# A change to a kernel

A Trainium2 kernel in raw Bass. Each change is traced through the code before it is run; then its result is given, and at the end why.

## The inputs

From the reference program:

~~~python
D_MODEL = 1024
BATCH = 1
SEQ = 512
DEPTH = 1
DEC_BATCH = 8
DEC_SEQ = 4
PAST_LEN = 4096
PAGE_SIZE = 128
HEAD_DIM = 64
NSA_HEADS = 8
NSA_KV_GROUPS = 2
NSA_REP = NSA_HEADS // NSA_KV_GROUPS
NSA_N_BRANCH = 3
CMP_BLOCK = 32
CMP_STRIDE = 16
CMP_SPAN = CMP_BLOCK // CMP_STRIDE
CMP_HIDDEN = 128
SEL_BLOCK = 64
N_SEL = 16
NSA_WINDOW = 512
BLOCKS_PER_PAGE = PAGE_SIZE // SEL_BLOCK
DIL_CONFIGS = ((128, 1), (512, 4), (2048, 16))
N_DIL_GROUPS = 3
DIL_HEADS = 8
SGU_CHUNK = 128
SGU_GROUPS = 8
SGU_WIDTH = SGU_GROUPS * HEAD_DIM
D_FF = 4 * D_MODEL
N_BRANCHES = 3
NSA_Q_W = NSA_HEADS * HEAD_DIM
NSA_KV_W = NSA_KV_GROUPS * HEAD_DIM
DIL_W = DIL_HEADS * HEAD_DIM
COL_SPLITS = (NSA_Q_W, 2 * NSA_N_BRANCH * NSA_KV_W, NSA_N_BRANCH * NSA_HEADS, 3 * N_DIL_GROUPS * DIL_W, 2 * SGU_WIDTH, N_BRANCHES * D_MODEL)
D_IN = sum(COL_SPLITS)
SPLIT_POINTS = tuple(int(c) for c in np.cumsum(COL_SPLITS)[:-1])
BLOCK_Q = 128
SEL_Q_BLOCK = 32
FORCED_SCORE = 1e4
RMS_EPS = 1e-6
~~~

The reference program's inputs, by name, type and shape:

~~~text
x_prompt: float32 [1, 512, 1024]
x_sample: float32 [8, 4, 1024]
cache_cmp_kv: float32 [320, 1, 128, 2, 2, 64]
cache_sel_kv: float32 [320, 1, 128, 2, 2, 64]
cache_win_kv: float32 [8, 1, 512, 2, 2, 64]
cache_dil1_kv: float32 [8, 1, 128, 2, 8, 64]
cache_dil2_kv: float32 [8, 1, 512, 2, 8, 64]
cache_dil3_kv: float32 [8, 1, 2048, 2, 8, 64]
page_table: int32 [8, 32]
norm_mix_g: float32 [1, 1024]
w_in: float32 [1, 1024, 10008]
cmp_pe: float32 [1, 2, 32, 64]
cmp_w1: float32 [1, 2, 2048, 128]
cmp_b1: float32 [1, 2, 128]
cmp_w2: float32 [1, 2, 128, 64]
sgu_ln_g: float32 [1, 512]
sgu_ln_b: float32 [1, 512]
sgu_w: float32 [1, 8, 128, 128]
sgu_b: float32 [1, 8, 128]
w_branch_a: float32 [1, 512, 1024]
w_branch_b: float32 [1, 512, 1024]
w_branch_c: float32 [1, 512, 1024]
w_out: float32 [1, 1024, 1024]
norm_mlp_g: float32 [1, 1024]
w_up: float32 [1, 1024, 4096]
w_down: float32 [1, 4096, 1024]
norm_final_g: float32 [1024]
~~~

## The kernel

This version passes the check below. Parts that the changes do not touch are left out, as marked.

~~~python
from contextlib import ExitStack
import numpy as np
import concourse.bass as bass
from concourse import mybir
F32 = mybir.dt.float32
I32 = mybir.dt.int32
ALU = mybir.AluOpType
ACT = mybir.ActivationFunctionType
AX = mybir.AxisListType
P = 128
D = 1024
KD = D // P
# ... lines 13 to 114 left out
U_KV = U_U + 4
U_DIL = U_KV + 7
U_MIX = U_DIL + 36
U_BR = U_MIX + 24
GP = 8
# ... lines 120 to 123 left out
def weight_stream(w_in, w_a, w_b, w_c, w_out, w_up, w_down):
# ... lines 125 to 141 left out
    for p in range(4):
        for n in range(9):
            unit(U_DIL + 10 * p + n, w_in, 1304 + n * 512 + P * p + np.arange(P))
# ... lines 145 to 147 left out
    for f in range(12):
        two = [P * (2 * (f // 3) + h) + np.arange(P) for h in range(2)]
        for h in range(2):
            u = 2 * f + h
            unit(U_MIX + u if u >= 4 else U_DIL + 10 * u + 9, w_in, at + f % 3 * D + two[h])
# ... lines 153 to 171 left out
        "win_v": win[:, :, 1].reshape(B, 4, P, P).transpose(0, 2, 1, 3),
    }
    k, v = [], []
    for c, dilation in zip(dil, (1, 4, 16)):
        r = min(dilation, S)
        rows = c.reshape(B, 128, dilation, 2, 512)[:, :, :r].transpose(0, 2, 1, 3, 4)
        k.append(rows[:, :, :, 0].reshape(B, r * 128, 4, P).transpose(0, 3, 2, 1))
        v.append(rows[:, :, :, 1].transpose(0, 2, 1, 3))
    out["dil_k0"] = k[0].reshape(B, P, 512)
    out["dil_k12"] = np.stack(k[1:], 1).transpose(0, 3, 1, 2, 4)
    out["dil_v"] = np.concatenate(v, 2)
    return out
class Chain:
    def __init__(self, eng, sem):
        self.eng, self.sem, self.n, self.base, self.per = eng, sem, 0, 0, 0
    def on(self, eng):
        self.eng = eng
        return self
    def link(self, ins):
        self.n += 1
        ins.then_inc(self.sem, 1)
        self.wait()
    def count(self, ins):
        self.n += 1
        ins.then_inc(self.sem, 1)
    def wait(self):
        at = self.base + self.n
        hold(self.eng, self.sem, at)
    def enter(self, turn, per):
        self.start, self.per, self.base = self.n, per, turn * per
    def leave(self, turns):
        got = self.n - self.start
        assert got == self.per, f"a turn of {self.sem} has {got} counts"
        self.n += self.per * (turns - 1)
        self.base = 0
MET = [None, 32]
def hold(eng, sem, value):
    if not isinstance(value, int):
        eng.wait_ge(*MET)
    eng.wait_ge(sem, value)
def trunk(nc, t):
    ctx = ExitStack()
    with ctx:
        def sb(name, shape, stack=ctx, dt=F32):
            return stack.enter_context(nc.sbuf_tensor(name, shape, dt))
        def sem(name):
            return ctx.enter_context(nc.semaphore(name))
        banks = [ctx.enter_context(nc.psum_tensor(f"bank{i}", [P, 512], F32)) for i in range(8)]
        con = sb("con", [P, C_END])
        row = sb("row", [P, R_END])
        norm_g = sb("norm_g", [P, 3, KD])
        hT = sb("hT", [P, KD, NT])
        oaT = sb("oaT", [P, R, NT])
        obT = sb("obT", [P, 4, NT])
        ocT = sb("ocT", [P, 4, NT])
        qaS = sb("qaS", [P, R, NS])
        kvS = sb("kvS", [P, 6, NS])
        qkS = sb("qkS", [P, 4, 9, NS])
        bgate = sb("bgate", [P, 2, 3])
        ident = con[:, C_ID:C_ID + P]
        ones = con[:, C_ONE:C_ONE + P]
        names = ("const_landed g_landed sq_ready ss_ready std_ready h_ready w_used "
                 "dve_chain act_chain bulk_done out_done store_done".split())
        sm = {n: sem(n) for n in names}
        x_landed = [sem(f"input_landed{k}") for k in range(KD)]
        w_landed = [sem(f"w_landed{i}") for i in range(RING)]
        MET[0] = sm["const_landed"]
        dve_chain = Chain(None, sm["dve_chain"])
        def ring_slot(wr, u):
            return wr[:, u % RING, :]
        class Track:
            put = 0
# ... lines 244 to 255 stand in the diff
                    dst[b, 0:w - S, :].rearrange("w c -> (w c)").rearrange(
                        "(m a n) -> a m n", a=16, m=m),
                    src[b, S:w, :].rearrange("w c -> (w c)").rearrange(
                        "(m a n) -> a m n", a=16, m=m),
                ).then_inc(sm["bulk_done"], 16)
                sent["n"] += 1
        def load_units(sp, wr, u0, n):
            for u in range(u0, u0 + n):
                if u >= RING:
                    sp.wait_ge(sm["w_used"], u - RING + 1)
                sp.dma_start(ring_slot(wr, u), t["w"][u]).then_inc(w_landed[u % RING], 16)
        def unit_landed(eng, u, turn=0, per=0):
            hold(eng, w_landed[u % RING], turn * (per // RING * 16) + 16 * (u // RING + 1))
        LAST_PAGE = t["cmp_pages"].shape[0] - 1
        def page_numbers(engine, at, n):
            return nc.values_load_multi_w_load_instructions(
                pt[0:1, at:at + n], engines=(engine,), min_val=0, max_val=LAST_PAGE,
                skip_runtime_bounds_check_because="the table is clamped on the chip")[1]
        pc = ExitStack()
        w1 = sb("w1", [P, 2, 16, HID], pc)
        w2 = sb("w2", [HID, 2, DH], pc)
        pe_t = sb("pe_t", [P, 2, 16], pc)
        b1 = sb("b1", [HID, 2], pc)
        bias = sb("bias", [HID, 2], pc)
        xk = sb("xk", [P, KD * NT], pc)
        xT = xk[:, :].rearrange("p (k q) -> p k q", k=KD)
        kc = xk[:, 0:B * NSEG].rearrange("p (b n) -> p b n", b=B)
        vc = xk[:, B * NSEG:2 * B * NSEG].rearrange("p (b c n) -> p b c n", b=B, c=2)
        pt = sb("pt", [1, B * PAGES], pc, I32)
        pR = ExitStack()
        p1 = ExitStack()
        p12 = ExitStack()
        wr = sb("wring", [P, RING, UNIT], pR)
        att = sb("att", [P, 5904], pR)
        ht = sb("ht", [P, 3, 4 * HT], pR)
        HH = {"B11": hT[:, 0:4, 0:HT], "T3": hT[:, 0:4, HT:NT], "B21": hT[:, 4:8, 0:HT],
              "B22": hT[:, 4:8, HT:NT]}
        for i, name in enumerate(("T1", "T2", "T4")):
            HH[name] = ht[:, i, :].rearrange("p (k q) -> p k q", k=4)
        att_m = sb("att_m", [P, 2, 6], pR)
        att_d = sb("att_d", [P, 2, 6], pR)
        qaT = sb("qaT", [P, R, SEQ], p12)
        kvT = sb("kvT", [P, 6, SEQ], p12)
        v_nat = sb("v_nat", [P, 2, NI, P], p12)
        gate_n = sb("gate_n", [P, NI, 24], p12)
        newn = sb("newn", [NS, 4, P], p12)
        gate_s = sb("gate_s", [NS, 24], p12)
        def sq(k):
            return oaT[:, k, :] if k < 4 else obT[:, k - 4, :]
        rstd = sb("rstd", [P, NT], p1)
        gate_t = sb("gate_t", [24, NT], p1)
        uT = att[:, 0:4 * NT].rearrange("p (n q) -> p n q", n=4)
        vn = att[:, 4 * NT:4 * NT + (NI + 1) * 512].rearrange("p (i c) -> p i c", i=NI + 1)
        tmp = att[:, 5 * NT + 2560 - NT:5 * NT + 2560]
        tmp2 = att[:, 5 * NT + 2560:6 * NT + 2560]
        mean = sb("mean", [P, 1], p1)
        var = sb("var", [P, NI + 1], p1)
        ln_gb = sb("ln_gb", [P, 2, 512], p1)
        wsT = sb("wsT", [P, 8, P], p1)
        ws4 = sb("ws4", [NS, 8, NS], p1)
        bs = sb("bs", [P, 4, P + NS], p1)
        rcol = sb("rcol", [P, NI + 1], p1)
        s_t_read = sem("t_read")
        s_t_readS = sem("t_readS")
        s_tr_ready = sem("tr_ready")
        s_tr_read = sem("tr_read")
        s_gexp = sem("gate_tanh")
# ... lines 323 to 360 left out
        def t_tile(pe, wr, u, n, turn=0, per=0, m=P):
            unit_landed(pe, u, turn, per)
# ... lines 363 to 372 left out
        with nc.Block() as block:
            @block.sync
            def _(sp):
# ... lines 376 to 394 left out
                load_units(sp, wr, RING, U_DIL - RING)
# ... lines 396 to 401 left out
                sp.dma_start(t["kvT"], kvT[:, :, :]).then_inc(sm["out_done"], 16)
                sp.dma_start(t["kvS"], kvS[:, :, :]).then_inc(sm["out_done"], 16)
                sp.wait_ge(s_v_ready, NI + 1)
                sp.dma_start(t["sgu_v"], vn[0:NS, NI, :]).then_inc(sm["out_done"], 16)
# ... lines 406 to 411 left out
            def _(pool):
                pool.wait_ge(s_sgl, 16 * 9)
                bulk_copies(pool, 4)
            @block.scalar
            def _(act):
                ch = Chain(act, sm["act_chain"])
# ... lines 418 to 467 left out
            def _(dve):
                ch = dve_chain.on(dve)
# ... lines 470 to 501 left out
                for i, at in enumerate(ROWS):
# ... lines 503 to 519 left out
                    dve.tensor_scalar(v, v, mean[0:m, 0:1], None, ALU.subtract).then_inc(s_ln, 1)
# ... lines 521 to 581 left out
            def _(pe):
                pe.wait_ge(sm["const_landed"], 32)
                for k in range(4):
                    if k % 2 == 0:
                        unit_landed(pe, U_V + k // 2)
# ... lines 587 to 595 left out
                for i in ROWS:
                    for k in range(4, KD):
                        if i == ROWS[0] and k % 2 == 0:
                            unit_landed(pe, U_V + k // 2)
# ... lines 600 to 614 left out
                for n in range(15):
# ... lines 616 to 619 left out
                    elif n >= 10:
# ... lines 621 to 765 left out
        class Parts:
# ... lines 767 to 770 left out
            def take(self, n=None):
                n = self.left if n is None else min(n, self.left)
# ... lines 773 to 1022 left out
        with nc.Block() as block:
            @block.sync
            def _(sp):
# ... lines 1026 to 1028 left out
                load_units(sp, wr, U_DIL, RING)
            @block.gpsimd
            def _(pool):
# ... lines 1032 to 1034 left out
                for i in range(2):
                    for b in range(B):
                        pool.dma_start(t["new_win"][b, 512 - S:512, P * i:P * i + P],
                                       newn[S * b:S * b + S, 2 + i, :]).then_inc(sm["store_done"], 16)
                pool.wait_ge(s_rows, 16)
                pool.wait_ge(sm["store_done"], 16 * 2 * B)
# ... lines 1041 to 1080 left out
            def _(dve):
                ch = dve_chain.on(dve)
# ... lines 1083 to 1106 left out
                for n in range(len(PAIRS)):
# ... lines 1108 to 1125 left out
                    elif n < 8:
                        out, x, y = (("T1", "T3", "B11"), ("T2", "B22", "T1"), ("T3", "B22", "T3"),
                                     ("T4", "B21", "T2"))[n // 2]
                        ch.link(dve.tensor_tensor(HH[out], HH[x], HH[y], ALU.subtract))
# ... lines 1130 to 1172 left out
        sum1, sum2 = w1f[:, 3328:3840], att[:, 5120:5632]
        px = att[:, 5632:5632 + HT]
        u2, u3 = con[:, C_MC:C_MC + HT], con[:, C_CMP:C_CMP + HT]
        s_hf = sem("product_ready")
        s_px = sem("first_product_kept")
        s_ps = sem("product_summed")
        s_pw = sem("weights_summed")
# ... lines 1180 to 1185 left out
        DPAIRS = 20 + (GP - 4) // 2
# ... lines 1187 to 1195 left out
        for b in range(STEPS):
            FIRST_GROUP += [FIRST_GROUP[-1] + (5 if b % 4 == 0 else 0) + flip_groups(b) + 1]
        def group_at(b, kind, k):
            at = FIRST_GROUP[b]
            if kind == "turn":
                return at + k
            at += 5 if b % 4 == 0 else 0
            return at + (k if kind == "flip" else flip_groups(b))
        def group_bank(n):
            return banks[4 + n % 2]
        def head(b, hh):
            return att[:, 2560 * (b % 2) + 1280 * hh:2560 * (b % 2) + 1280 * hh + 1280]
        class Fill:
            def __init__(self):
                self.n, self.left = 0, 140
            def step(self, b):
                self.left = 35 if b < 12 else 28 * (DPAIRS - 20) // 4
            def take(self, n=None):
                n = self.left if n is None else min(n, self.left)
                self.left -= n
                self.n += n
                return range(self.n - n, self.n)
        def ends(mults):
            return [(n // 28, DORDER[n // 4 % 7]) for n in mults if n % 4 == 3]
        def product_at(p, n):
            return 7 * p + DORDER.index(n)
        def product_bank(p, n):
            return banks[6 + product_at(p, n) % 2][:, 0:HT]
        def quarters(p):
            a, b = ring_slot(wr, U_DIL + 2 * p), ring_slot(wr, U_DIL + 2 * p + 1)
            return a[:, 0:512], a[:, 512:1024], b[:, 0:512], b[:, 512:1024]
        def unit_home(s):
            if s >= 40:
                return dq2[:, 0, s - 40, :]
            return obT[:, 3, :] if s % 10 == 9 else dq2[:, s // 10 % 2, s % 10, :]
        def gate_of(s):
            return s - 36 if s >= 40 else s // 10
        def is_gate(s):
            return s >= 40 or s % 10 == 9
        def products_pe(pe, mults):
            for m in mults:
                p, n, k = m // 28, DORDER[m // 4 % 7], m % 4
                q = m // 4
                if k == 0:
                    if n == 1:
                        for u in range(2):
                            unit_landed(pe, U_DIL + 2 * p + u)
                    if n in (6, 7, 5, 3):
                        pe.wait_ge(s_pw, 4 * p + {6: 3, 7: 2, 5: 1, 3: 4}[n])
                    if q >= 2:
                        pb, nb = (q - 2) // 7, DORDER[(q - 2) % 7]
                        if nb == 1:
                            pe.wait_ge(s_px, pb + 1)
                        else:
                            pe.wait_ge(s_ps, 7 * pb + DREAD[nb])
                a11, a12, a21, a22 = quarters(p)
                w, x = {1: (a11, "B11"), 2: (a12, "B21"), 3: (a12, "B22"), 4: (a22, "T4"),
                        5: (sum1, "T1"), 6: (sum2, "T2"), 7: (a21, "T3")}[n]
                mm = pe.matmul(product_bank(p, n), w[:, P * k:P * k + P], HH[x][:, k, :],
# ... lines 1255 to 1275 stand in the diff
                    act.wait_ge(s_hf, product_at(p, 1) + 1)
                    if p:
                        act.wait_ge(s_ps, 7 * (p - 1) + 2)
                    act.activation(px, product_bank(p, 1), ACT.Copy).then_inc(s_px, 1)
                if n == 3:
                    for u in range(2):
                        s = 2 * p + u
                        if is_gate(s):
                            act.wait_ge(s_ps, 7 * p + 7)
                            act.activation(unit_home(s), unit_home(s), ACT.Tanh, scale=0.5
                                           ).then_inc(s_gt, 1)
        def sums_dve(dve, mults):
            for p, n in ends(mults):
                if n == 1:
                    continue
                a, b = unit_home(2 * p), unit_home(2 * p + 1)
                at, x = 7 * p, product_bank(p, n)
                dve.wait_ge(s_hf, product_at(p, n) + 1)
                if n == 2:
                    s = 2 * p
                    if s % 10 == 0 and 20 <= s < 40:
                        dve.wait_ge(s_st[s // 10 % 2], 16 * (s // 20))
                    elif s >= 40:
# ... lines 1299 to 1305 stand in the diff
                    dve.wait_ge(s_ps, at + 2)
                    dve.tensor_tensor(u3, x, u2, ALU.add).then_inc(s_ps, 1)
                elif n == 4:
                    s = 2 * p + 1
                    if s < 40 and s % 10 == 9 and s > 10:
                        g = gate_of(s) - 1
                        dve.wait_ge(s_gs[g % 2], 32 + 16 * (g // 2))
                    dve.wait_ge(s_ps, at + 3)
                    dve.tensor_tensor(b[:, 0:HT], x, u3, ALU.add).then_inc(s_ps, 1)
# ... lines 1315 to 1325 stand in the diff
            t, i, w, wc, first, nt = step_of(b)
            if i == 0:
                projected(pe, t, 6)
            if b:
                pe.wait_ge(s_sr, NBLOCKS + 2 * b)
            q = dq2[:, t % 2]
            for m, g in ((0, 1), (2, 2)):
                for hh in range(2):
                    r = slice(hh * DH, hh * DH + DH)
                    last = pe.matmul(banks[m + hh][:, 0:w], q[r, g, i * P:i * P + P], q[r, 3 + g, 0:w],
                                     start=True, stop=True)
            last.then_inc(s_sc, 1)
        def scores_c_pe(pe, b):
            t, i, w, wc, first, nt = step_of(b)
            pe.wait_ge(s_sr, NBLOCKS + 2 * b + 1)
            q = dq2[:, t % 2]
            for hh in range(2):
                r = slice(hh * DH, hh * DH + DH)
                last = pe.matmul(banks[hh][:, 0:wc], q[r, 0, i * P:i * P + P],
                                 q[r, 3, first * P:i * P + P], start=True, stop=True)
            last.then_inc(s_sc, 1)
        def group_free_pe(pe, n):
            if n >= 2:
                pe.wait_ge(s_fa, GROUPS2 + n - 1)
        def turn_pe(pe, b, k):
            t, n = b // 4, group_at(b, "turn", k)
            projected(pe, t, 9)
            group_free_pe(pe, n)
            if k < 3:
                for i in range(NI):
                    last = pe.transpose(group_bank(n)[:, i * P:i * P + P],
                                        dq2[:, t % 2, 6 + k, i * P:i * P + P], ident)
            else:
                for m in range(4 if k == 3 else 2):
                    last = pe.transpose(group_bank(n)[0:NS, m * P:m * P + P],
                                        dq2[:, t % 2, 3 + 4 * (k - 3) + m, SEQ:NT], ident)
            last.then_inc(s_fl, 1)
        def turn_act(act, b, k):
            t, n = b // 4, group_at(b, "turn", k)
            act.wait_ge(s_fl, GROUPS2 + n + 1)
            if k < 3:
                act.activation(dv3[:, k, :], group_bank(n)[:, :], ACT.Copy).then_inc(s_fa, 1)
                return
            if k == 3 and t:
                act.wait_ge(s_nd, 96 * t)
            m = 4 if k == 3 else 2
            act.activation(newd[:, 4 * (k - 3):4 * (k - 3) + m, :].rearrange("p n c -> p (n c)"),
                           group_bank(n)[0:NS, 0:m * P], ACT.Copy).then_inc(s_fa, 1)
        def flip3_pe(pe, b, k):
            t, i, w, wc, first, nt = step_of(b)
            n = group_at(b, "flip", k)
            tiles = range(4 * k, min(4 * k + 4, 2 * nt))
            pe.wait_ge(s_prob, NBLOCKS + 2 * b + (1 if tiles[-1] < nt else 2))
            group_free_pe(pe, n)
            for m in tiles:
                hh, c = m // nt, m % nt
                last = pe.transpose(group_bank(n)[:, (m % 4) * P:(m % 4) * P + P],
                                    head(b, hh)[:, c * P:c * P + P], ident)
            last.then_inc(s_fl, 1)
# ... lines 1385 to 1421 left out
                    ins = dve.tensor_tensor(head(b, hh)[:, at:at + n], banks[bank + hh][:, 0:n], m,
                                            ALU.add)
                    if hh and g < 2:
                        ins.then_inc(s_sr, 1)
                    else:
                        ch.count(ins)
        def max3_dve(dve, ch, b, hh):
            n = P * step_of(b)[5]
            dve.wait_ge(s_sr, NBLOCKS + 2 * b + 2)
            ch.wait()
            m = att_m[:, b % 2, hh:hh + 1]
            ch.link(dve.tensor_reduce(m, head(b, hh)[:, 0:n], AX.X, ALU.max))
            dve.tensor_scalar(m, m, -SCALE, None, ALU.mult).then_inc(s_mx, 1)
        def exp3_act(act, b, hh):
            x = head(b, hh)[:, 0:P * step_of(b)[5]]
            act.wait_ge(s_mx, NBLOCKS + 2 * b + hh + 1)
            act.activation(x, x, ACT.Exp, scale=SCALE, bias=att_m[:, b % 2, hh:hh + 1],
                           accum_out=att_d[:, b % 2, hh:hh + 1]).then_inc(s_exp, 1)
        def norm3_dve(dve, ch, b, hh):
            x, d = head(b, hh)[:, 0:P * step_of(b)[5]], att_d[:, b % 2, hh:hh + 1]
            dve.wait_ge(s_exp, NBLOCKS + 2 * b + hh + 1)
            ch.link(dve.reciprocal(d, d))
            dve.tensor_scalar(x, x, d, None, ALU.mult).then_inc(s_prob, 1)
        with nc.Block() as block:
            @block.sync
            def _(sp):
                def store_gate(g):
                    s = 10 * g + 9 if g < 4 else 36 + g
                    sp.wait_ge(s_gt, g + 1)
                    sp.dma_start(t["scr_gates"][g], unit_home(s)).then_inc(s_gs[g % 2], 16)
                def store_turn(p):
                    projected(sp, p, 9)
                    sp.dma_start(t["dilT"][p], dq2[:, p % 2, 3:9, 0:SEQ]).then_inc(s_st[p % 2], 16)
                    store_gate(p)
                def store_new(p):
                    sp.wait_ge(s_fa, GROUPS2 + group_at(4 * p, "turn", 4) + 1)
                    for g in range(3):
                        w = WINS[g]
                        for kv in range(2):
                            sp.dma_start(
                                t[f"new_dil{g + 1}"].rearrange(
                                    "b w (k p c) -> b w k p c", k=2, p=4)[:, w - S:w, kv, p, :],
                                newd[:, 3 * kv + g, :]).then_inc(s_nd, 16)
                for p in range(3, DPAIRS):
                    sp.wait_ge(s_hf, 7 * (p - 3) + 7)
                    for u in range(2):
                        u = U_DIL + 2 * p + u
                        sp.dma_start(ring_slot(wr, u), t["w"][u]).then_inc(w_landed[u % RING], 16)
                    if p % 5 == 3 and p > 3:
                        store_turn((p - 8) // 5)
                    if p % 5 == 4 and p > 4:
                        store_new((p - 9) // 5)
                store_turn(3)
                store_new(3)
                for g in range(4, GP):
                    store_gate(g)
                for i in range(2):
                    sp.wait_ge(s_st[i], 32)
                    sp.wait_ge(s_gs[i], 16 + 16 * GP // 2)
# ... lines 1481 to 1487 stand in the diff
                keeps_act(act, fill.take(120))
                for hh in range(2):
                    exp3_act(act, 0, hh)
                keeps_act(act, fill.take())
                for b in range(STEPS):
                    fill.step(b)
                    keeps_act(act, fill.take(4))
                    if b % 4 == 0:
                        for k in range(5):
                            turn_act(act, b, k)
                            keeps_act(act, fill.take(1))
                    for k in range(flip_groups(b)):
                        flip3_act(act, b, k)
                        keeps_act(act, fill.take(2))
                    keeps_act(act, fill.take(2))
                    if b + 1 < STEPS:
                        for hh in range(2):
                            exp3_act(act, b + 1, hh)
                    values3_act(act, b)
                    keeps_act(act, fill.take())
            @block.vector
# ... lines 1509 to 1516 stand in the diff
                mask3_dve(dve, ch, 0, (0,))
                for hh in range(2):
                    max3_dve(dve, ch, 0, hh)
                    sums_dve(dve, fill.take(8))
                for hh in range(2):
                    norm3_dve(dve, ch, 0, hh)
                    sums_dve(dve, fill.take(4))
                sums_dve(dve, fill.take())
                for b in range(STEPS):
                    fill.step(b)
                    more = b + 1 < STEPS
                    g = flip_groups(b)
                    if more:
                        mask3_dve(dve, ch, b + 1, (1, 2))
                    sums_dve(dve, fill.take(4))
                    if b % 4 == 0:
                        p = b // 4
                        projected(dve, p, 9)
                        ch.count(dve.tensor_copy(qkS[:, p, :, :], dq2[:, p % 2, :, SEQ:NT]))
                        sums_dve(dve, fill.take(5))
                    sums_dve(dve, fill.take(2))
                    if more:
                        mask3_dve(dve, ch, b + 1, (0,))
                        max3_dve(dve, ch, b + 1, 0)
                    sums_dve(dve, fill.take(g))
                    if more:
                        max3_dve(dve, ch, b + 1, 1)
                    sums_dve(dve, fill.take(g))
                    if more:
                        norm3_dve(dve, ch, b + 1, 0)
                    sums_dve(dve, fill.take(4))
                    if more:
                        norm3_dve(dve, ch, b + 1, 1)
                    sums_dve(dve, fill.take())
                dve.wait_ge(s_hf, 7 * DPAIRS)
                ch.count(dve.tensor_tensor(HH["T3"], HH["B22"], HH["T3"], ALU.subtract))
            @block.tensor
            def _(pe):
                fill = Fill()
                products_pe(pe, fill.take(92))
                scores_ab_pe(pe, 0)
                products_pe(pe, fill.take(12))
                scores_c_pe(pe, 0)
                products_pe(pe, fill.take())
                for b in range(STEPS):
                    fill.step(b)
                    more = b + 1 < STEPS
                    if more:
                        scores_ab_pe(pe, b + 1)
                    products_pe(pe, fill.take(4))
                    if b % 4 == 0:
                        for k in range(5):
                            turn_pe(pe, b, k)
                            products_pe(pe, fill.take(1))
                    for k in range(flip_groups(b)):
                        flip3_pe(pe, b, k)
                        products_pe(pe, fill.take(2))
                        if k == 0 and more:
                            scores_c_pe(pe, b + 1)
# ... lines 1576 to 1584 left out
        NQ = 4
# ... lines 1586 to 1664 left out
        def quad_landed(eng, n):
            for who in range(2):
                got = sum(quad_shares(m)[who] for m in range(n % NQ, n + 1, NQ))
                if quad_shares(n)[who]:
                    eng.wait_ge(s_ql[n % NQ][who], 16 * got)
        def quad_read(eng, n):
            name, gg, c = QUADS[n]
            if name == "win_k":
                eng.wait_ge(s_w, gg + 1)
            elif name == "sel":
                eng.wait_ge(s_s, 8 * gg + c + 1)
            elif name == "sel_v":
                eng.wait_ge(s_e, 10 * gg + c + 1)
            elif name == "win_v":
                eng.wait_ge(s_e, 10 * gg + 9)
            elif name == "dil_k":
                eng.wait_ge(s_ds, 9 * gg + c + 1)
            else:
                eng.wait_ge(s_dvv, 10 * gg + c + 1)
        def load_quad(eng, engine, who, n):
# ... lines 1685 to 1687 left out
            if n >= NQ:
                quad_read(eng, n - NQ)
            slot = ring[:, n % NQ, :, :]
            done = s_ql[n % NQ][who]
            if name in ("sel", "sel_v"):
                kv = int(name == "sel_v")
                for j in (2 * who, 2 * who + 1):
                    pages = page_numbers(engine, (GB * gg + j) * PAGES + 4 * c, 4)
                    for i, page in enumerate(pages):
                        eng.dma_start(
                            slot[:, j, P * i:P * i + P],
                            t["sel_pages"][bass.ds(page, 1), :, P * kv:P * kv + P].rearrange(
                                "o p n -> (o p) n")).then_inc(done, 16)
# ... lines 1701 to 1704 left out
            elif name == "win_v":
                src = t["win_v"][b].rearrange("j p c n -> p j (c n)")
            elif name == "dil_v":
                src = t["dil_v"][b, :, c, :].rearrange("j p n -> p j n")
            elif c == 0:
# ... lines 1710 to 1712 left out
            eng.dma_start(slot, src).then_inc(done, 16)
# ... lines 1714 to 1745 left out
        def select_dve(dve, ch, gg):
# ... lines 1747 to 1766 left out
            ch.link(dve.tensor_scalar(sc[:, :], sc[:, :], TAKEN, 1.0, ALU.is_equal, ALU.subtract))
# ... lines 1768 to 1876 left out
        def flip_pe(pe, gg, k):
# ... lines 1878 to 1882 left out
            elif at == 2:
# ... lines 1884 to 2013 left out
        def gate_pe(pe, halves):
            for h in halves:
# ... lines 2016 to 2020 left out
                elif h == GATES_K:
# ... lines 2022 to 2041 left out
        with nc.Block() as block:
# ... lines 2043 to 2101 left out
            def _(dve):
                ch = dve_chain.on(dve)
# ... lines 2104 to 2206 left out
        def stream_landed(eng, x):
            s = x % 6
            eng.wait_ge(w_landed[s], 16 * (-(-(U_MIX + GP - s) // RING) + x // 6 + 1))
# ... lines 2210 to 2218 left out
        def weights6(f):
            a11, a12, a21, a22 = parts(12 + 2 * f, 2, f)
            s = [ws[:, f % 2, i, :] for i in range(3)]
            return {"A11": a11, "A12": a12, "S3": a21, "A22": a22, "S1": s[0], "S2": s[1], "S4": s[2]}
# ... lines 2223 to 2231 left out
        def input_sum(dve, b, n):
            out, x, y = {"T1": ("T1", "T3", "B11"), "T2": ("T2", "B22", "T1"),
                         "T3": ("T3", "B22", "T3"), "T4": ("T4", "B21", "T2")}[n]
            return dve.tensor_tensor(b[out], b[x], b[y], ALU.subtract)
        def weight_sum(dve, w, n):
            out, x, y, op = (("S1", "S3", "A22", ALU.add), ("S2", "S1", "A11", ALU.subtract),
                             ("S3", "A11", "S3", ALU.subtract), ("S4", "A12", "S2", ALU.subtract))[n]
# ... lines 2239 to 2244 left out
        def made6(eng, at, n):
            if n == 3:
                eng.wait_ge(s_bu, at + 1)
            else:
                eng.wait_ge(s_bm, 6 * at + ORDER.index(n) + 1)
        def sum_of_squares_pe(pe, hf, bank, added, ready, done):
# ... lines 2251 to 2255 left out
            mm.then_inc(done, 1)
        def residual_dve(dve, x, p, p1, scale, s_done, base, made, kept, s_last):
# ... lines 2258 to 2275 left out
            if s_last is not None:
# ... lines 2277 to 2290 left out
            if s_last is not None:
# ... lines 2292 to 2298 left out
            if s_last is not None:
# ... lines 2300 to 2304 left out
            if s_last is not None:
# ... lines 2306 to 2323 left out
        with nc.Block() as block:
# ... lines 2325 to 2357 left out
            def _(dve):
                ch = dve_chain.on(dve)
                def weight_sum6(f, n):
# ... lines 2361 to 2365 left out
                    elif n in (1, 3):
# ... lines 2367 to 2413 left out
            def _(pe):
# ... lines 2415 to 2425 left out
                for f in range(4):
# ... lines 2427 to 2429 left out
                    for o, n in enumerate(ORDER):
# ... lines 2431 to 2433 left out
                        elif o == 0 and f > 1:
                            pe.wait_ge(s_bs, 11 * (f - 1))
                        elif o == 1:
                            pe.wait_ge(s_bk, f)
                        elif o > 1:
# ... lines 2439 to 2481 left out
        def weight_tiles(v):
            a11, a12, a21, a22 = parts(U7 + 2 * v, 2, v)
            s = ws[:, v % 2, :, :]
            return {"A11": a11, "A12": a12, "S3": a21, "A22": a22, "S1": s[:, 0, :], "S2": s[:, 1, :],
                    "S4": s[:, 2, :]}
        def pair_landed(eng, v):
            for x in range(U7 + 2 * v, U7 + 2 * v + 2):
                stream_landed(eng, x)
# ... lines 2490 to 2504 left out
        with nc.Block() as block:
            @block.sync
            def _(sp):
# ... lines 2508 to 2511 left out
                for hf in range(2):
                    for m in range(2 if hf == 0 else 4):
                        n = 4 if hf == 0 else 2
                        sp.wait_ge(sm["h_ready"], 3 * KD + KD * hf + n * m + n)
                        sp.dma_start(t["yT"][:, n * m:n * m + n, HT * hf:HT * hf + HT],
                                     hT[:, n * m:n * m + n, HT * hf:HT * hf + HT]
                                     ).then_inc(sm["out_done"], 16)
# ... lines 2519 to 2546 left out
            def _(dve):
                ch = dve_chain.on(dve)
                def weight_sum7(v, n):
# ... lines 2550 to 2553 left out
                    elif n in (1, 3):
# ... lines 2555 to 2660 left out
            def _(pe):
# ... lines 2662 to 2668 left out
                                           stop=(k == KD - 1))
                            if k == KD - 1:
                                mm.then_inc(s_pr if u + hf < 2 else s_u7, 1)
                for i in range(1, 16):
                    w = weight_tiles(i)
                    pair_landed(pe, i)
                    for o, n in enumerate(ORDER):
                        if i == 1:
                            if o >= 3:
                                pe.wait_ge(s_ar, AR + FIRST.index(o - 3) + 1)
                        elif o == 1:
                            pe.wait_ge(s_ar, kept(i - 1))
                        elif o > 1:
                            pe.wait_ge(s_rd, up_read(i - 1, SEVEN[ORDER[o - 1]]))
                        elif i > 2:
                            pe.wait_ge(s_rd, up_read(i - 2, 7))
                        if n in (6, 7, 3):
                            pe.wait_ge(s_wt, WT + 4 * (i - 1) + {6: 2, 7: 3, 3: 4}[n])
                        if i == 1 and n in (6, 7, 4):
                            pe.wait_ge(s_th, {6: 2, 7: 4, 4: 4}[n])
                        a, b = FACTORS[n]
                        product(pe, prod_bank7(i, n), w[a], H[b], 4, True, True
                                ).then_inc(s_pr if n != 3 else s_u7, 1)
                for jp in range(4):
                    for g in range(4):
                        v = 16 + 4 * jp + g
                        w = weight_tiles(v)
                        pair_landed(pe, v)
                        for o, n in enumerate(ORDER):
                            if g == 0:
                                if o == 1:
                                    pe.wait_ge(s_ar, kept(15 + jp))
                                elif o == 0 and jp < 2:
                                    pe.wait_ge(s_rd, up_read(14 + jp, 7))
                                elif o == 0:
                                    pe.wait_ge(s_dr, DR + 11 * (jp - 2) + 11)
                                elif jp == 0:
                                    pe.wait_ge(s_rd, up_read(15, SEVEN[ORDER[o - 1]]))
                                else:
                                    pe.wait_ge(s_dr, DR + 11 * (jp - 1) + ELEVEN[ORDER[o - 1]])
                            if jp == 0 and o == 0:
                                pe.wait_ge(s_at, at_sums(4 * g + 3))
                            if n in (6, 7, 3):
                                pe.wait_ge(s_wt, WT + 4 * (v - 1) + {6: 2, 7: 3, 3: 4}[n])
                            a, b = FACTORS[n]
                            mm = product(pe, prod_bank7(16 + jp, n), w[a], TB[g, b], 4, g == 0,
                                         g == 3)
                            if o == 6:
                                mm.then_inc(s_u7, 1)
                            elif g == 3:
                                mm.then_inc(s_dp, 1)
                            if v == 31 and n in (5, 3):
                                hf = 0 if n == 5 else 1
                                sum_of_squares_pe(pe, hf, banks[hf][:, 0:HT], (s_xa, 10), (s_xl6, 2 + hf + 1),
                                                  sm["ss_ready"])
        p7.close()
        p6.close()
        with nc.Block() as block:
            @block.sync
            def _(sp):
                sp.wait_ge(sm["out_done"], 48 + 16 * 6)
                sp.wait_ge(sm["store_done"], 256)
                sp.wait_ge(sm["bulk_done"], 16 * sent["n"])
_OUTS = [("yT", (P, KD, NT)), ("kvT", (P, 6, SEQ)), ("kvS", (P, 6, NS)), ("dilT", (4, P, 6, SEQ)),
         ("new_win", (B, 512, 256)), ("new_dil1", (B, 128, 1024)), ("new_dil2", (B, 512, 1024)),
         ("new_dil3", (B, 2048, 1024)), ("sgu_v", (NS, 512))]
_SCRATCH = [("scr_gates", (24, P, NT)), ("scr_gate", (B, G, S, R, 3)), ("scr_v", (NS, 2, P))]
_IN = [("xT", (P, KD, NT)), ("con", (P, C_END)), ("row", (P, R_END)), ("norm_g", (P, 3, KD)),
       ("w", (N_UNITS, P, UNIT)), ("ln_g", (1, 512)), ("ln_b", (1, 512)), ("wsT", (P, 8, P)),
       ("ws4", (NS, 8, NS)), ("bs", (2, 4, P + NS)),
       ("w1", (P, 2, 16, HID)), ("w2", (HID, 2, DH)), ("pe_t", (P, 2, 16)), ("b1", (HID, 2)),
       ("page_table", (1, B * PAGES)), ("cmp_pages", (320, P, 256)), ("sel_pages", (320, P, 256)),
       ("win_k", (B, P, 512)), ("win_v", (B, P, 4, P)), ("dil_k0", (B, P, 512)),
       ("dil_k12", (B, 4, 2, P, 512)), ("dil_v", (B, P, 9, 512)),
       ("cache_win", (B, 512, 256)), ("cache_dil1", (B, 128, 1024)), ("cache_dil2", (B, 512, 1024)),
       ("cache_dil3", (B, 2048, 1024))]
DEBUG = []
def kernel(x_prompt, x_sample, cache_cmp_kv, cache_sel_kv, cache_win_kv, cache_dil1_kv,
           cache_dil2_kv, cache_dil3_kv, page_table, norm_mix_g, w_in, cmp_pe, cmp_w1, cmp_b1,
           cmp_w2, sgu_ln_g, sgu_ln_b, sgu_w, sgu_b, w_branch_a, w_branch_b, w_branch_c, w_out,
           norm_mlp_g, w_up, w_down, norm_final_g):
    import concourse.bacc as _bacc
    from concourse.bass_utils import run_bass_kernel_spmd as _run
    f = lambda a: np.asarray(a)
    x = np.concatenate([f(x_prompt)[0], f(x_sample).reshape(NS, D)], 0)
    con, row = shape_constants()
    a = {
        "xT": x.reshape(NT, KD, P).transpose(2, 1, 0),
        "con": con, "row": row,
        "norm_g": np.stack([f(norm_mix_g)[0], f(norm_mlp_g)[0], f(norm_final_g)]
                           ).reshape(3, KD, P).transpose(2, 0, 1),
        "w": weight_stream(f(w_in)[0], f(w_branch_a)[0], f(w_branch_b)[0], f(w_branch_c)[0],
                           f(w_out)[0], f(w_up)[0], f(w_down)[0]),
        "ln_g": f(sgu_ln_g), "ln_b": f(sgu_ln_b),
        "wsT": f(sgu_w)[0].transpose(2, 0, 1),
        "ws4": np.tile(f(sgu_w)[0, :, :S, :S].transpose(2, 0, 1), (B, 1, B)),
        "bs": np.concatenate([f(sgu_b)[0], np.tile(f(sgu_b)[0, :, :S], (1, B))], 1
                             ).reshape(4, 2, P + NS).transpose(1, 0, 2),
        "w1": f(cmp_w1)[0].reshape(2, 16, P, HID).transpose(2, 0, 1, 3),
        "w2": f(cmp_w2)[0].transpose(1, 0, 2),
        "pe_t": f(cmp_pe)[0].reshape(2, 16, P).transpose(2, 0, 1),
        "b1": f(cmp_b1)[0].T,
        **sample_caches(f(cache_cmp_kv)[:, 0], f(cache_sel_kv)[:, 0], f(cache_win_kv)[:, 0],
                        [f(c)[:, 0] for c in (cache_dil1_kv, cache_dil2_kv, cache_dil3_kv)]),
        "page_table": f(page_table).reshape(1, B * PAGES),
        "cache_win": f(cache_win_kv).reshape(B, 512, 256),
        "cache_dil1": f(cache_dil1_kv).reshape(B, 128, 1024),
        "cache_dil2": f(cache_dil2_kv).reshape(B, 512, 1024),
        "cache_dil3": f(cache_dil3_kv).reshape(B, 2048, 1024),
    }
    nc = _bacc.Bacc("TRN2", target_bir_lowering=False, num_devices=1)
    t, arrays = {}, {}
    for name, shape in _IN:
        v = np.ascontiguousarray(a[name])
        assert v.shape == shape, (name, v.shape, shape)
        arrays[f"in_{name}"] = v
        t[name] = nc.dram_tensor(f"in_{name}", shape, mybir.dt.from_np(v.dtype),
                                 kind="ExternalInput").ap()
    for name, shape in _OUTS:
        t[name] = nc.dram_tensor(f"out_{name}", shape, F32, kind="ExternalOutput").ap()
    for name, shape in _SCRATCH:
        t[name] = nc.dram_tensor(name, shape, F32, kind="Internal").ap()
    for name in DEBUG:
        t["dbg_" + name] = nc.dram_tensor("dbg_" + name, (P, 4, NT), F32, kind="ExternalOutput").ap()
    trunk(nc, t)
# ... lines 2794 to 2809 left out
~~~

## The check

Each version is built for the chip and then run in the instruction-level simulator with its race detector on. The run must end, and the outputs must be finite and agree with the reference within bounds. A version can fail by a data race, a semaphore race, a deadlock, NaN or inf, wrong values, a read of memory that it has not written, or a refusal by the build. The simulator fills memory that was never written with NaN and refuses most reads of bytes that still belong to an earlier tile.

## Change 1, to the kernel above

~~~diff
--- before.py
+++ after.py
@@ -244,12 +244,14 @@
         bulk = [("dil3", b) for b in range(B)] + [("dil2", b) for b in range(B)] \
             + [("dil1", b) for b in range(B)] + [("win", b) for b in range(B)]
         sent = {"n": 0}
-        def bulk_copies(eng, n):
+        def bulk_copies(eng, n, trail=None):
             for name, b in bulk[sent["n"]:sent["n"] + n]:
                 src, dst = t["cache_" + name], t["new_" + name]
                 w, c = src.shape[1], src.shape[2]
                 n_el = (w - S) * c
-                if sent["n"] and sent["n"] % 2 == 0:
+                if trail is not None:
+                    eng.wait_ge(sm["bulk_done"], 16 * (sent["n"] - trail))
+                elif sent["n"] and sent["n"] % 2 == 0:
                     eng.wait_ge(sm["bulk_done"], 16 * sent["n"])
                 m = {"dil3": 73, "dil2": 16, "dil1": 4, "win": 4}[name]
                 eng.dma_start(
@@ -1255,21 +1257,19 @@
                                start=(k == 0), stop=(k == 3))
                 if k == 3:
                     mm.then_inc(s_hf, 1)
-        def weights_dve(dve, p, n):
-            if p == DPAIRS:
-                return
+        def weights_pool(pool, p):
             a11, a12, a21, a22 = quarters(p)
-            if n == 0:
-                for u in range(2):
-                    unit_landed(dve, U_DIL + 2 * p + u)
-                dve.tensor_tensor(sum1, a21, a22, ALU.add).then_inc(s_pw, 1)
-                dve.tensor_tensor(a21, a11, a21, ALU.subtract).then_inc(s_pw, 1)
-            elif n == 1:
-                dve.wait_ge(s_pw, 4 * p + 1)
-                dve.tensor_tensor(sum2, sum1, a11, ALU.subtract).then_inc(s_pw, 1)
-            else:
-                dve.wait_ge(s_pw, 4 * p + 3)
-                dve.tensor_tensor(a12, a12, sum2, ALU.subtract).then_inc(s_pw, 1)
+            for u in range(2):
+                unit_landed(pool, U_DIL + 2 * p + u)
+            if p:
+                pool.wait_ge(s_hf, product_at(p - 1, 5) + 1)
+            pool.tensor_tensor(sum1, a21, a22, ALU.add).then_inc(s_pw, 1)
+            pool.wait_ge(s_pw, 4 * p + 1)
+            pool.tensor_tensor(a21, a11, a21, ALU.subtract).then_inc(s_pw, 1)
+            pool.tensor_tensor(sum2, sum1, a11, ALU.subtract).then_inc(s_pw, 1)
+            pool.wait_ge(s_pw, 4 * p + 3)
+            pool.wait_ge(s_hf, product_at(p, 2) + 1)
+            pool.tensor_tensor(a12, a12, sum2, ALU.subtract).then_inc(s_pw, 1)
         def keeps_act(act, mults):
             for p, n in ends(mults):
                 if n == 1:
@@ -1299,7 +1299,6 @@
                         dve.wait_ge(s_st[0], 32)
                     dve.wait_ge(s_px, p + 1)
                     dve.tensor_tensor(a[:, 0:HT], x, px, ALU.add).then_inc(s_ps, 1)
-                    weights_dve(dve, p, 2)
                 elif n == 6:
                     dve.tensor_tensor(u2, x, px, ALU.add).then_inc(s_ps, 1)
                 elif n == 7:
@@ -1315,11 +1314,9 @@
                 elif n == 5:
                     dve.tensor_tensor(b[:, HT:NT], x, u3, ALU.add).then_inc(s_ps, 1)
                     dve.tensor_tensor(u2, x, u2, ALU.add).then_inc(s_ps, 1)
-                    weights_dve(dve, p + 1, 0)
                 else:
                     dve.wait_ge(s_ps, at + 6)
                     dve.tensor_tensor(a[:, HT:NT], x, u2, ALU.add).then_inc(s_ps, 1)
-                    weights_dve(dve, p + 1, 1)
         def projected(eng, t, units):
             eng.wait_ge(s_ps, 7 * (5 * t + (3 if units == 6 else 5)))
         def scores_ab_pe(pe, b):
@@ -1481,7 +1478,10 @@
                 sp.wait_ge(s_nd, 96 * 4)
             @block.gpsimd
             def _(pool):
-                bulk_copies(pool, len(bulk) - sent["n"])
+                for p in range(DPAIRS):
+                    weights_pool(pool, p)
+                    k = (1 - p % 2 if p < 8 else 2 if p < 12 else 3)
+                    bulk_copies(pool, min(k, len(bulk) - sent["n"]), 2)
             @block.scalar
             def _(act):
                 fill = Fill()
@@ -1509,8 +1509,6 @@
             def _(dve):
                 ch = dve_chain.on(dve)
                 fill = Fill()
-                weights_dve(dve, 0, 0)
-                weights_dve(dve, 0, 1)
                 sums_dve(dve, fill.take(92))
                 mask3_dve(dve, ch, 0, (1, 2))
                 sums_dve(dve, fill.take(12))
~~~

### Trace

1. The diff, hunk by hunk.
 - `bulk_copies` gains `trail`: with it, every copy waits on `bulk_done` for `16 * (sent["n"] - trail)`.
 - `weights_dve` becomes `weights_pool`: `sum1`, `sum2`, `a21` and `a12` are written by gpsimd, with `s_pw`, `s_hf` and `w_landed` waits.
 - Three calls inside `sums_dve` go (n of 2, 5 and the last).
 - The gpsimd block now runs `weights_pool(pool, p)` for p below `DPAIRS`, then `min(k, len(bulk) - sent["n"])` copies with trail 2.
 - The two opening calls on the vector engine go.

2. Product order. `DORDER` is in left-out lines, but the counts on `s_ps` give it. n=2 makes `at+1`; n=6 makes the second count, since n=7 waits `at + 2`; n=4 waits `at + 3`; n=5 adds two; the last waits `at + 6` and makes seven. In `keeps_act`, n=3 waits `7 * p + 7`. The order is 1, 2, 6, 7, 4, 5, 3, so `product_at(p, 2)` is 7p+1 and `product_at(p, 5)` is 7p+5.

3. `s_pw` numbering. The pool makes `sum1` (4p+1), `a21` (4p+2), `sum2` (4p+3) and `a12` (4p+4). The PE waits `{6: 3, 7: 2, 5: 1, 3: 4}`, the same numbering. For p=0 the counts are 1 to 4, for p=10 41 to 44, for p=21 85 to 88. Only this one queue increments the semaphore in the printed lines, so the numbers still name the right tensors.

4. Does the pool read its own results too early? `sum2` reads `sum1` after `pool.wait_ge(s_pw, 4 * p + 1)`. The in-place write of `a21` follows that wait too, so `sum1`'s read of `a21` is finished. `a12` reads `sum2` after `4 * p + 3`. Each core serves the same 16 partitions in every instruction. These lines are ordered.

5. Overwrites against the PE. `sum1` for p≥1 waits `product_at(p - 1, 5) + 1` = 7p-1; for p=1 that is 6, so product 5 of pair 0 has read `sum1`. Product 6 of p-1, the reader of `sum2`, has a lower index, and matmuls complete in order by the Trainium skill (the TensorE page). `a12` waits for `product_at(p, 2) + 1`, that is 2 for p=0 and 149 for p=21. Product 2 is the one that needs the original `a12`, and product 3 waits 4p+4. The old lines took these orders from their place in `sums_dve`; the new waits state them.

6. Ring slots. SP reloads pair p's slots after `s_hf` reaches `7 * (p - 3) + 7`. The last product of pair p-3 is product 3, which waited `s_pw` 4(p-3)+4, so every pool access to those slots is complete. New contents are guarded by `unit_landed(pool, U_DIL + 2 * p + u)`. This closes.

7. Can pool and PE wait on each other? The pool's `a12` needs product 2 of the same pair. Product 2 needs no `s_pw`; its bank wait is for the last sum of p-1, whose product took `a12` of p-1. Product 6 needs `sum2`, which the pool makes before waiting for product 2. Copies sit between pairs and wait only on copies already issued. No cycle appears.

8. Legality. All operands are float32 SBUF views: ring slots, `w1f` and `att`. GpSimd never touches PSUM here. The removed vector calls carried only their own unit and `s_pw` waits; the sums keep theirs on `s_hf`, `s_px` and `s_ps`.

9. Number of copies. The even p below 8 give 4, p of 8 to 11 give 8, and p of 12 to 21 give 30, total 42. At most 28 remain after the first four, so `min` stops at the list's end and every cache copy is sent. The closing wait `16 * sent["n"]` still matches.

10. Now the throttle. The old path waits at even counts for `16 * sent["n"]`, the total of every copy issued so far; the increments that meet it are unambiguous. The new path waits for `16 * (n - 2)` while n copies have been issued. Taking n=4 on entry, as the printed lines suggest: the first block waited 32 with two issued, then sent two more. At p=0 the wait is 32, already met. Copy number five goes out.

11. At p=2, n=5 and the wait is 48. Copies 3, 4 and 5 may all be in flight on `bulk_done`. Does 48 name copy 3? The Trainium skill (the DMA page) says a DMA's engines post their +1 separately, completion is not ordered between DMAs, and with two in flight on one semaphore such a wait can pass before the earlier one has landed. Sixteen counts drawn from copies 3, 4 and 5 meet it. The same holds at p=4 (64 with 6 issued), and near the end with n=31 (464 with 31 issued).

12. Does another line order those increments? All copies take the same semaphore and the same queue, and no wait between issues demands a full total. Elsewhere the code keeps separate semaphores for overlapping transfers: `s_st[p % 2]`, `s_gs[g % 2]`, `w_landed[u % RING]`. The wait protects no data, since copies go to separate destinations, so values would be right; the ambiguity of the wait itself remains.

13. Weighing. The moved weight sums look ordered at every read and overwrite, the riskiest being `a12`, closed by the `product_at(p, 2) + 1` wait. What remains is the trailing wait on `bulk_done`, which different copies' increments can meet on every schedule from the second new copy on. A race detector that checks semaphores should refuse it. The residual doubt is whether copies on one gpsimd queue are treated as completing in order. The forecast is a semaphore race.

Verdict before the run: it fails with a semaphore race (chance of passing: 30 in 100).

### Result

The version failed with a semaphore race.

~~~text
SemaphoreRace: Pool (I-6092) waits for semaphore $109 bulk_done >= 80, which can be met by Pool (I-6026) (incremented it to 80) and also by Pool (I-6070) (incremented it to 112): on hardware the wait may pass after either.
~~~

## Trying a fix

Step 11 found this fault. The message's wait, 80, is `16 * (7 - 2)` at p=6: I-6026 is copy five (to 80), I-6070 copy seven (to 112). With each copy in flight on its own semaphore, three rotating ones keep trail 2.

~~~diff
--- before.py
+++ after.py
@@ -245,4 +245,5 @@
             + [("dil1", b) for b in range(B)] + [("win", b) for b in range(B)]
         sent = {"n": 0}
+        lanes = [[sm["bulk_done"], 0], [sem("bulk_done1"), 0], [sem("bulk_done2"), 0]]
         def bulk_copies(eng, n, trail=None):
             for name, b in bulk[sent["n"]:sent["n"] + n]:
@@ -250,6 +251,9 @@
                 w, c = src.shape[1], src.shape[2]
                 n_el = (w - S) * c
+                lane = lanes[0]
                 if trail is not None:
-                    eng.wait_ge(sm["bulk_done"], 16 * (sent["n"] - trail))
+                    if lane[1]:
+                        eng.wait_ge(lane[0], 16 * lane[1])
+                    lanes.insert(trail, lanes.pop(0))
                 elif sent["n"] and sent["n"] % 2 == 0:
                     eng.wait_ge(sm["bulk_done"], 16 * sent["n"])
@@ -260,5 +264,6 @@
                     src[b, S:w, :].rearrange("w c -> (w c)").rearrange(
                         "(m a n) -> a m n", a=16, m=m),
-                ).then_inc(sm["bulk_done"], 16)
+                ).then_inc(lane[0], 16)
+                lane[1] += 1
                 sent["n"] += 1
         def load_units(sp, wr, u0, n):
@@ -2727,5 +2732,6 @@
                 sp.wait_ge(sm["out_done"], 48 + 16 * 6)
                 sp.wait_ge(sm["store_done"], 256)
-                sp.wait_ge(sm["bulk_done"], 16 * sent["n"])
+                for done, count in lanes:
+                    sp.wait_ge(done, 16 * count)
 _OUTS = [("yT", (P, KD, NT)), ("kvT", (P, 6, SEQ)), ("kvS", (P, 6, NS)), ("dilT", (4, P, 6, SEQ)),
          ("new_win", (B, 512, 256)), ("new_dil1", (B, 128, 1024)), ("new_dil2", (B, 512, 1024)),
~~~

Copy five waits for all 64 counts of `bulk_done`; afterwards each semaphore is waited to its full total before its next copy, so no wait has two candidates and at most three copies are in flight. The final totals are 224, 144 and 144, which is 32 copies. Two more semaphores and any unseen wait on `bulk_done` are the new risks. The moved sums may still hide a fault, though their orders were traced as closed. Chance of passing: 77 in 100.

The patched version passed the check.

The run confirms the patched program in the simulator; it was not run on a chip. It cures the fault: each trailing copy waits for the full total of its own semaphore, except copies six and seven, which are the first on theirs and wait for nothing. By the printed lines copy five waits for four copies where the change waited for two. The forecast's unseen wait on `bulk_done` was a guess at left-out lines. No other printed place needs mending.

## Why change 1 failed

The DMA page of the Trainium skill gives the rule: engines post their +1 separately, and copies on one queue need not complete in order. Before the change, `16 * sent["n"]` at even counts was the full total, which no partial mix meets.

On a chip the early pass would only loosen the throttle: destinations are separate, and the last block waits for the full total. The printed code shows no wrong data.

The trace in hindsight. The forecast was right. Step 11 decided it, by counting issued copies against the awaited total.

Step 13 is false in "from the second new copy on": the wait reported is the one before the fourth new copy. The waits for 48 and 64 came earlier and were not reported; likely copies three and four were already ordered by then. If so, the statement in step 12 that "no wait between issues demands a full total" goes too far. Step 11 goes wrong in the same way where it says that counts in flight meet 48 and that the same holds for 64; its method is right.

Step 10 took four copies on entry as an assumption. The message fits it: 80 and 112 are the fifth and seventh totals, and the ids lie 44 apart, which is four turns of the loop (p of 1 to 4) at ten instructions each, plus a wait and a copy in each of the two even turns. The result settles the doubt in step 13 that one queue might count as ordered: it does not. The patched version keeps `weights_pool` unchanged and passes, which supports steps 3 to 8 in the simulator.

To carry over. When a wait asks for fewer counts than have been issued on one semaphore, check whether an increment that it does not count can supply them, being ordered neither after the wait nor after the increments that it counts; a wait for the full issued total, or one semaphore per in-flight slot, is unambiguous.
